# A change to a kernel

A Trainium2 kernel in raw Bass. Each change is traced through the code before it is run; then its result is given, and at the end why.

## The inputs

From the reference program:

~~~python
D_MODEL = 1024
BATCH = 1
SEQ = 128
DEPTH = 2
DEC_BATCH = 1
DEC_SEQ = 512
PAST_LEN = 128
GRID_W = 64
N_BRANCH = 4
BR_W = 512
H_A = 4
DK_A = 128
DV_A = 128
CHUNK = 64
CONV_K = 3
HY_BANDS = 16
HY_EMB = 1 + 2 * HY_BANDS
HY_FF = 64
H_C = 4
DH_C = 128
WIN_R = 8
WIN_C = 16
H_D = 4
DQK_D = 64
DV_D = 128
Q_BLOCK = 128
ROPE_BASE = 10000.0
EPS = 1e-6
N_A = 4 * BR_W + 4 * H_A
N_B = 4 * BR_W
N_C = 4 * BR_W
N_D = 4 * BR_W
N_IN = N_A + N_B + N_C + N_D
kernel_name = 'hybrid_prefix_diffusion_trunk_step'
~~~

The reference program's inputs, by name, type and shape:

~~~text
x_prompt: float32 [1, 128, 1024]
x_sample: float32 [1, 512, 1024]
state_gdn: float32 [1, 2, 2, 4, 128, 128]
cache_nat_kv: float32 [1, 2, 2, 4, 128, 128]
cache_diff_kv: float32 [1, 2, 2, 4, 128, 128]
c: float32 [1, 1024]
c_ctx: float32 [1024]
w_mod: float32 [2, 1024, 3072]
b_mod: float32 [2, 3072]
g_pre: float32 [2, 1024]
g_post: float32 [2, 1024]
w_in: float32 [2, 1024, 8208]
gdn_conv: float32 [2, 3, 1536]
gdn_a_log: float32 [2, 2, 4]
gdn_dt_bias: float32 [2, 2, 4]
gdn_norm: float32 [2, 128]
hy_conv: float32 [2, 3, 1536]
hy_w1: float32 [2, 33, 64]
hy_b1: float32 [2, 64]
hy_w2: float32 [2, 64, 64]
hy_b2: float32 [2, 64]
hy_w3: float32 [2, 64, 1024]
hy_b3: float32 [2, 1024]
hy_decay: float32 [2, 1024]
hy_skip: float32 [2, 2, 512]
nat_rpb: float32 [2, 4, 15, 31]
diff_lam: float32 [2, 4, 64]
diff_norm: float32 [2, 128]
w_branch: float32 [2, 4, 512, 1024]
w_merge: float32 [2, 1024, 4096]
b_merge: float32 [2, 4096]
w_out: float32 [2, 1024, 1024]
~~~

## The kernel

This version passes the check below. Parts that the changes do not touch are left out, as marked.

~~~python
import concourse.bass as bass
from concourse import mybir
from contextlib import ExitStack
import math
import numpy as np
DEPTH, D, NT, SAMPLE, PROMPT = 2, 1024, 640, 512, 128
HALF = NT // 2
TILES, KT, HEADS, W = 5, 8, 4, 128
GRID_W, WIN_R, WIN_C = 64, 8, 16
BANDS, HY_EMB, HY_FF = 16, 33, 64
EPS = 1e-6
LEVELS = 7
SP1 = NT + 1
CONV_TILE = [0, 128, 256, 384, 513]
BIAS_W = 14 * GRID_W
RING, SPLITS = 2, 2
MOD_RING = 4
UNIT, MERGE_BLOCKS = 4, 12
MOD_BLOCKS, BRANCH_BLOCKS, OUT_BLOCKS = 24, HEADS * UNIT + MERGE_BLOCKS, 8
BRANCH_PROJ = HEADS * UNIT + 8
SPLIT_BLOCKS = 4 * BRANCH_BLOCKS + OUT_BLOCKS
# ... lines 22 to 26 left out
def program(nc, I, O):
    f32, f32r, u8 = mybir.dt.float32, mybir.dt.float32r, mybir.dt.uint8
    ALU, ACT, AX = mybir.AluOpType, mybir.ActivationFunctionType, mybir.AxisListType
    ctx = ExitStack()
    with ctx:
        def sb(name, shape, dt=f32):
            return ctx.enter_context(nc.sbuf_tensor(name, [shape[0], int(np.prod(shape[1:]))], dt))
# ... lines 34 to 40 left out
        h_hi_v, h_lo_v = view(h_hi, KT, NT), view(h_lo, KT, NT)
# ... lines 42 to 49 left out
        tmp640 = sb("tmp640", [128, NT])
# ... lines 51 to 55 left out
        swap = sb("swap", [128, 128])
        dist = sb("dist", [128, TILES])
        neg_half = sb("neg_half", [128, 16])
# ... lines 59 to 68 left out
        lam_s = sb("lam_s", [128, 8])
# ... lines 70 to 78 left out
        stat = sb("stat", [128, 64])
        AREA = 16800
        area = sb("area", [128, AREA])
        class Area:
            def __init__(self, at=0):
                self.at = at
            def take(self, *dims):
                n = int(np.prod(dims))
                v = view(area, *dims, at=self.at)
                self.at += n
                assert self.at <= AREA, self.at
                return v
        psum_a = [ctx.enter_context(nc.psum_tensor(f"proj{i}", [128, 1024], f32)) for i in range(2)]
        M = ctx.enter_context(nc.psum_tensor("mix", [128, 2048], f32))
# ... lines 93 to 100 left out
            def at(self, layer, n):
                return layer * (self.per * self.step) + n * self.step + self.first
        def held(eng):
            eng.sem_inc(passed[eng.engine.name], 1)
        def per_unit(name, k=1, step=1, first=0):
            return Signal(name, HEADS * k, step=step, first=first)
        raw_in = [Signal(f"raw_in{s}", MOD_BLOCKS // MOD_RING + (SPLIT_BLOCKS // RING if s < RING else 0), step=16)
                  for s in range(MOD_RING)]
        hi_ready = Signal("weight_hi_ready", SPLIT_BLOCKS, first=RING)
        lo_ready = Signal("weight_lo_ready", SPLIT_BLOCKS, first=RING)
        block_done = Signal("block_done", SPLIT_BLOCKS, first=SPLITS)
        proj_taken = Signal("proj_taken", 4 * BRANCH_PROJ + OUT_BLOCKS, first=2)
# ... lines 113 to 117 left out
        rope_in = [Signal(f"rope_in{i}", 1, step=16) for i in range(2)]
# ... lines 119 to 152 left out
        A_s_out, A_stored = per_unit("A_s_out", step=16), per_unit("A_stored")
        A_o, A_ot, A_y = per_unit("A_o"), per_unit("A_ot"), per_unit("A_y")
        B_const = [Signal(f"B_const{i}", 1, step=16) for i in range(4)]
        B_conv = per_unit("B_conv", 3)
        B_win, B_filt_mm, B_filt = per_unit("B_win"), per_unit("B_filt_mm"), per_unit("B_filt")
        B_h_mm, B_h = per_unit("B_h_mm"), per_unit("B_h")
        B_tr, B_vt, B_u, B_y0, B_inv = (per_unit(n, 2) for n in ("B_tr", "B_vt", "B_u", "B_yf", "B_inv"))
        B_z1, B_y = per_unit("B_z1"), per_unit("B_y")
        def attention(n, dma, once, each):
            return {**{k: per_unit(f"{n}_{k}", step=16) for k in dma}, **{k: per_unit(f"{n}_{k}") for k in once},
# ... lines 163 to 171 stand in the diff
        gate_diag, gate_mm, gate_bc = Signal("gate_diag", 1), Signal("gate_mm", 1), Signal("gate_bc", 1)
        y_sq, y_rn, x_new = Signal("y_sq", 1), Signal("y_rn", 1), Signal("x_new", 1)
        x_back = Signal("x_back", 1, step=16)
        x_reload = Signal("x_reload", 1, step=16)
        x_out = Signal("x_out", 0, step=16)
        pre = Area()
        x_tm = pre.take(TILES, D)
        x_n_v = pre.take(TILES, D)
# ... lines 180 to 183 left out
        end = Area(TILES * D)
# ... lines 185 to 199 left out
        X = a.take(2, TILES, 128)
# ... lines 201 to 203 left out
        S = a.take(2, 128)
# ... lines 205 to 219 left out
        bo = Area(B_over)
        vt_b, Yf, z1 = bo.take(TILES, 128), bo.take(8, 128), bo.take(NT)
        t1, t2 = view(tmp640, 4, 128), view(gate_sg_t, 4, 128)
        c_ = Area()
        qT, kT, vT, gT = c_.take(NT), c_.take(NT), c_.take(NT), c_.take(NT)
        v_t = c_.take(TILES, 128)
        k_p = c_.take(128)
        ctx_k, ctx_v = c_.take(128), c_.take(128)
        bias = c_.take(BIAS_W)
# ... lines 229 to 238 stand in the diff
            return v.rearrange("p (b c) -> p b c", b=2)
        def raw_uses(n):
            return n // RING + (MOD_BLOCKS // MOD_RING + 1)
        def base(b):
# ... lines 243 to 249 stand in the diff
        def start(eng):
            eng.wait_ge(started, 1)
        block = ctx.enter_context(nc.Block())
        @block.sync
        def _(sp):
            for s in Signal.all:
                if s.per and s.first:
                    sp.sem_inc(s.sem, s.first)
            sp.drain().then_inc(started, 1)
            start(sp)
            with sp.Fori(0, DEPTH) as layer:
                def load(slot, src):
                    sp.dma_start(raw[:, slot, :, :], src.rearrange("p (k c) -> p k c", k=KT)).then_inc(raw_in[slot].sem, raw_in[slot].step)
# ... lines 263 to 290 left out
        def _(pool):
            P = nc.gpsimd
            start(pool)
            for dst, src in ((ident, I["ident"]), (ones, I["ones"]), (tri_t, I["tri"]), (strict_t, I["strict"]),
                             (level_in, I["level"]), (swap, I["swap"]), (dist, I["dist"]), (small_t, I["small"]),
                             (vecs_t, I["vecs"]), (cond_raw, I["cond"])):
                pool.dma_start(dst[:, :], src).then_inc(consts_in.sem, 16)
            P.memset(neg_half[:, :], -0.5).then_inc(exponent_set.sem, exponent_set.step)
            pool.dma_start(x_tm[:, 0:4, :], I["x_sample"].rearrange("(t p) d -> p t d", p=128)).then_inc(x_in.sem, x_in.step)
            pool.dma_start(x_tm[:, 4, :], I["x_prompt"]).then_inc(x_in.sem, x_in.step)
            pool.dma_start(O["x"][0:SAMPLE, :], I["x_sample"]).then_inc(x_out.sem, 16)
            pool.dma_start(O["x"][SAMPLE:NT, :], I["x_prompt"]).then_inc(x_out.sem, 16)
            pool.wait_ge(x_out.sem, 32)
# ... lines 304 to 313 stand in the diff
                pool.dma_start(hy_w12[0:HY_FF, :], I["w12"][layer, :, :]).then_inc(layer_in2[2].sem, layer_in2[2].step)
                pool.dma_start(feat[:, :], I["feat"]).then_inc(layer_in2[3].sem, layer_in2[3].step)
                power(layer, x_sq, 1, x_rn, 5)
                pool.wait_ge(h_ready.sem, h_ready.at(layer, KT))
                held(pool)
                pool.wait_ge(hid_sin.sem, hid_sin.at(layer, 2))
                held(pool)
                P.memset(pad, 0.0).then_inc(pad_zero.sem, pad_zero.step)
                with pool.Fori(0, HEADS) as h:
# ... lines 323 to 325 left out
                    pool.dma_start(S, I["state"][layer, h, :, :].rearrange("p (a b) -> p a b", a=2)).then_inc(A_s_in.sem, A_s_in.step)
# ... lines 327 to 349 left out
                with pool.Fori(0, HEADS) as h:
                    pool.wait_ge(C["y"].sem, C["y"].at(layer, h))
                    held(pool)
                    pool.dma_start(ctx_k, I["nat_kT"][layer, h, :, :]).then_inc(C["in0"].sem, C["in0"].step)
                    pool.dma_start(ctx_v, I["nat_v"][layer, h, :, :]).then_inc(C["in1"].sem, C["in1"].step)
                    pool.dma_start(bias, I["bias"][layer, h, :, :]).then_inc(C["in2"].sem, C["in2"].step)
                    pool.wait_ge(C["vt"].sem, C["vt"].at(layer, h + 1))
                    held(pool)
                    pool.dma_start(O["nat"][layer, 0, h, :, :], k_p).then_inc(C["kv0"].sem, C["kv0"].step)
                    pool.dma_start(O["nat"][layer, 1, h, :, :], v_t[:, 4, :]).then_inc(C["kv1"].sem, C["kv1"].step)
                    pool.wait_ge(C["kv0"].sem, C["kv0"].at(layer, h + 1))
                    held(pool)
                    pool.wait_ge(C["kv1"].sem, C["kv1"].at(layer, h + 1))
                    held(pool)
                    P.drain().then_inc(C["stored"].sem, C["stored"].step)
                pool.wait_ge(C["y"].sem, C["y"].at(layer, HEADS))
# ... lines 366 to 386 stand in the diff
                power(layer, y_sq, 1, y_rn, 5)
                pool.wait_ge(x_new.sem, x_new.at(layer, 1))
                held(pool)
                pool.dma_start(O["x"].rearrange("(t p) d -> p t d", p=128), x_tm).then_inc(x_back.sem, x_back.step)
                pool.wait_ge(x_back.sem, x_back.at(layer, 1))
                held(pool)
        @block.tensor
        def _(pe):
# ... lines 395 to 397 left out
            def mm(out, l, r, start=True, stop=True):
                return T.matmul(out, l, r, start=start, stop=stop)
            def tr(out, src):
                return T.transpose(out, src, ident[:, :])
            def product(static, act_hi, act_lo, kts, w0, out, part=None):
                s = static % SPLITS
                pairs = ((w_hi, act_hi), (w_hi, act_lo), (w_lo, act_hi))
                for k in part or range(kts):
                    for j, (w, t) in enumerate(pairs):
                        a, z = (k == 0 and j == 0), (k == kts - 1 and j == 2)
                        mm(out[:, 0:HALF], w[:, s, w0 + k, :], t[:, k, 0:HALF], a, z)
                        last = mm(out[:, 512:512 + HALF], w[:, s, w0 + k, :], t[:, k, HALF:NT], a, z)
                return last
            def project(layer, n, p, static, pstatic, parts=None):
# ... lines 412 to 418 left out
                def piece(i):
                    last = product(*args, part=range(i * KT // parts, (i + 1) * KT // parts))
                    if i == parts - 1:
                        last.then_inc(block_done.sem, block_done.step)
                return piece
            with pe.Fori(0, DEPTH) as layer:
# ... lines 425 to 459 left out
                for k in range(KT):
                    cols = slice(16 * k, 16 * k + 16)
# ... lines 462 to 466 left out
                piece = project(layer, 0, 0, 0, 0, 4)
# ... lines 468 to 484 left out
                def unit(b, h, j, parts=None):
                    return project(layer, h * UNIT + (base(b) + j), h * UNIT + (pbase(b) + j), j, j, parts)
                pe.wait_ge(ab_done.sem, ab_done.at(layer, 1))
                held(pe)
                with pe.Fori(0, HEADS) as h:
# ... lines 490 to 498 left out
                    piece = unit(0, h, 4, 4)
# ... lines 500 to 621 left out
                with pe.Fori(0, HEADS) as h:
# ... lines 623 to 628 left out
                    piece = unit(1, h, 3, 2)
# ... lines 630 to 654 left out
                with pe.Fori(0, HEADS) as h:
# ... lines 656 to 661 left out
                    tr(M[:, 1664:1792], kT[:, SAMPLE:NT]).then_inc(C["tr"].sem, C["tr"].step)
                    for i in range(3):
                        pe.wait_ge(C[f"in{i}"].sem, C[f"in{i}"].at(layer, h + 1))
                    def scores(m):
                        if m:
                            pe.wait_ge(C["mx"].sem, C["mx"].at(layer, h * 5 + m))
                        q = qT[:, 128 * m:128 * m + 128]
                        if m < 4:
                            mm(M[:, 0:512], q, kT[:, 0:SAMPLE])
                            mm(M[:, 512:640], q, ctx_k).then_inc(C["s"].sem, C["s"].step)
                        else:
                            mm(M[:, 512:640], q, kT[:, SAMPLE:NT]).then_inc(C["s"].sem, C["s"].step)
                    scores(0)
                    unit(2, h, 3)
                    pe.wait_ge(C["vt"].sem, C["vt"].at(layer, h + 1))
                    for m in range(5):
                        if m < 4:
                            scores(m + 1)
                        if m < 4:
                            if m % 2 == 0:
                                piece = unit(2, h, 4 + m // 2, 2)
                            piece(m % 2)
                        pe.wait_ge(C["pn"].sem, C["pn"].at(layer, h * 5 + (m + 1)))
                        if m:
                            pe.wait_ge(C["pt"].sem, C["pt"].at(layer, h * 5 + m))
                        for t in range(0 if m < 4 else 4, TILES):
                            last = tr(M[:, 1024 + 128 * t:1152 + 128 * t], s_buf[:, m % 2, 128 * t:128 * t + 128])
                        last.then_inc(C["pt_mm"].sem, C["pt_mm"].step)
                    pe.wait_ge(C["pt"].sem, C["pt"].at(layer, h * 5 + 5))
                    pe.wait_ge(C["mx"].sem, C["mx"].at(layer, h * 5 + 5))
                    for t in range(TILES):
# ... lines 693 to 748 stand in the diff
                    if n == 0:
                        pe.wait_ge(merged_step.sem, merged_step.at(layer, 32))
                    if n >= 2:
                        pe.wait_ge(ytm.sem, ytm.at(layer, n - 1))
                    for t in range(TILES):
                        last = tr(M[:, 1024 * (n % 2) + 128 * t:1024 * (n % 2) + 128 * t + 128],
                                  y_cm[:, n % 2, 128 * t:128 * t + 128])
                    last.then_inc(yt_mm.sem, yt_mm.step)
                pe.wait_ge(gate_diag.sem, gate_diag.at(layer, 1))
                pe.wait_ge(proj_taken.sem, proj_taken.at(layer, pbase(4)))
# ... lines 759 to 769 left out
        def _(act):
            A = nc.scalar
# ... lines 772 to 774 left out
            def copy(out, x, scale=1.0):
                return A.activation(out, x, ACT.Copy, scale=scale)
            def split_hi(layer, n, static):
                r, s = static % RING, static % SPLITS
                act.wait_ge(raw_in[r].sem, raw_in[r].at(layer, raw_uses(n)))
                act.wait_ge(block_done.sem, block_done.at(layer, n - SPLITS + 1))
                copy(w_hi[:, s, :, :], raw[:, r, :, :]).then_inc(hi_ready.sem, hi_ready.step)
            def taken(instruction):
                instruction.then_inc(proj_taken.sem, proj_taken.step)
            act.wait_ge(x_in.sem, 2 * x_in.step)
            with act.Fori(0, DEPTH) as layer:
                def rows(g):
# ... lines 787 to 835 left out
                def unit_hi(b, h, j):
                    split_hi(layer, h * UNIT + (base(b) + j), j)
# ... lines 838 to 875 left out
                def merge(b):
                    def pair(i, q, ahead=True):
                        n = i * 6 + (base(b) + HEADS * UNIT + 3 * q)
                        step = i * 4 + (8 * b + 2 * q)
                        for s in range(2):
                            act.wait_ge(block_done.sem, block_done.at(layer, n + s + 1))
                            act.wait_ge(merged_step.sem, merged_step.at(layer, step + s - 1))
                            taken(A.activation(halves(gate_sg[:, s, :]), banks(psum_a[s]), ACT.Sigmoid,
                                               bias=vecs[:, layer, bass.ds(i * 4 + (V_BMERGE + 8 * b + 2 * q + s), 1)]))
# ... lines 885 to 918 left out
                def evacuate(b, X_, h):
                    for j, dst in enumerate((qT, kT, vT)):
                        taken(copy(halves(dst), banks(head_block(b, h, j)), (128.0 if b == 2 else 64.0) ** -0.5 if j == 0 else 1.0))
                    act.wait_ge(X_["tr"].sem, X_["tr"].at(layer, h + 1))
                    act.wait_ge(X_["stored"].sem, X_["stored"].at(layer, h))
                    copy(v_t, M[:, 1024:1664].rearrange("p (t c) -> p t c", t=5))
                    copy(k_p, M[:, 1664:1792]).then_inc(X_["vt"].sem, X_["vt"].step)
                def gate(b, X_, h):
                    p = head_block(b, h, 3)
                    act.wait_ge(X_["y"].sem, X_["y"].at(layer, h))
                    taken(A.activation(halves(gT), banks(p), ACT.Silu))
                with act.Fori(0, HEADS) as h:
                    evacuate(2, C, h)
                    def probs(m):
                        act.wait_ge(C["mx"].sem, C["mx"].at(layer, h * 5 + (m + 1)))
                        cols = slice(0 if m < 4 else SAMPLE, NT)
                        A.activation(s_buf[:, m % 2, cols], s_buf[:, m % 2, cols], ACT.Exp, bias=stat[:, m:m + 1],
                                               accum_out=stat[:, 8 + m:9 + m]).then_inc(C["p"].sem, C["p"].step)
                    probs(0)
                    gate(2, C, h)
                    for m in range(5):
                        if m < 4:
                            probs(m + 1)
                        act.wait_ge(C["pt_mm"].sem, C["pt_mm"].at(layer, h * 5 + (m + 1)))
                        if m < 4:
                            copy(PT[:, :, 128 * m:128 * m + 128], M[:, 1024:1664].rearrange("p (t c) -> p t c", t=5)).then_inc(C["pt"].sem, C["pt"].step)
                        else:
                            copy(PTp, M[:, 1536:1664]).then_inc(C["pt"].sem, C["pt"].step)
                        if m in (1, 3):
# ... lines 948 to 976 stand in the diff
                copy(gate_b[:, 1, :], psum_a[1][:, :]).then_inc(gate_bc.sem, gate_bc.step)
                for n in range(OUT_BLOCKS):
                    act.wait_ge(block_done.sem, block_done.at(layer, base(4) + n + 1))
                    if n >= 2:
                        act.wait_ge(yt_mm.sem, yt_mm.at(layer, n - 1))
                    taken(copy(halves(y_cm[:, n % 2, :]), banks(psum_a[n % 2])))
                    if n < OUT_BLOCKS - 2:
                        split_hi(layer, base(4) + n + 2, n + 2)
                act.wait_ge(ytm.sem, ytm.at(layer, OUT_BLOCKS))
                held(act)
                for t in range(TILES):
                    A.drain()
# ... lines 989 to 991 left out
        def _(dve):
# ... lines 993 to 999 left out
            def mul(out, a_, b_):
                return tt(out, a_, b_, ALU.mult)
            def add(out, a_, b_):
                return tt(out, a_, b_, ALU.add)
            def fence():
                held(dve)
                dve.drain()
            def over(v, *shape):
                return v.to_broadcast([128, *shape])
            def per_tile(cols):
                return over(cols.unsqueeze(2), TILES, 128)
            def all_tiles(mask):
                return over(mask.unsqueeze(1), TILES, 128)
            def split_lo(layer, n, static):
                r, s = static % RING, static % SPLITS
                dve.wait_ge(raw_in[r].sem, raw_in[r].at(layer, raw_uses(n)))
                dve.wait_ge(hi_ready.sem, hi_ready.at(layer, n + 1))
                tt(w_lo[:, s, :, :], raw[:, r, :, :], w_hi[:, s, :, :].bitcast(f32), ALU.subtract).then_inc(lo_ready.sem, lo_ready.step)
            def split_y(h, sig):
                fence()
                V.tensor_copy(y_hi[:, h, :], tmp640[:, :])
                fence()
                tt(y_lo[:, h, :], tmp640[:, :], y_hi[:, h, :].bitcast(f32), ALU.subtract).then_inc(sig.sem, sig.step)
            def unit_lo(layer, b, h, j):
                split_lo(layer, h * UNIT + (base(b) + j), j)
            def rms(layer, tile, sq, ss, rn, n_ss, done):
                mul(sq, tile, tile)
                fence()
                V.tensor_reduce(stat[:, 0:5], sq, AX.X, ALU.add)
                fence()
                V.tensor_scalar(stat[:, 0:5], stat[:, 0:5], 1.0 / 128, EPS, ALU.mult, ALU.add).then_inc(ss.sem, ss.step)
                dve.wait_ge(rn.sem, rn.at(layer, n_ss))
                mul(tile, tile, per_tile(stat[:, 0:5])).then_inc(done.sem, done.step)
            with dve.Fori(0, DEPTH) as layer:
# ... lines 1034 to 1310 left out
                with dve.Fori(0, HEADS) as h:
# ... lines 1312 to 1316 left out
                            dve.wait_ge(C["pt_mm"].sem, C["pt_mm"].at(layer, h * 5 + (m - 1)))
# ... lines 1318 to 1322 left out
                        V.tensor_reduce(stat[:, m:m + 1], s if m < 4 else s[:, SAMPLE:NT], AX.X, ALU.max, negate=True).then_inc(C["mx"].sem, C["mx"].step)
                    logits(0)
                    unit_lo(layer, 2, h, 5)
                    for m in range(5):
# ... lines 1327 to 1329 left out
                        V.reciprocal(stat[:, 16 + m:17 + m], stat[:, 8 + m:9 + m])
                        fence()
                        cols = slice(0 if m < 4 else SAMPLE, NT)
                        V.tensor_scalar(s_buf[:, m % 2, cols], s_buf[:, m % 2, cols], stat[:, 16 + m:17 + m], None, ALU.mult).then_inc(C["pn"].sem, C["pn"].step)
                        if m in (2, 4):
                            unit_lo(layer, 2, h, 5 + m // 2)
                    dve.wait_ge(C["pv"].sem, C["pv"].at(layer, h + 1))
                    fence()
# ... lines 1338 to 1390 stand in the diff
                for n in range(OUT_BLOCKS):
                    if n < OUT_BLOCKS - 2:
                        split_lo(layer, base(4) + n + 2, n + 2)
                    dve.wait_ge(yt_mm.sem, yt_mm.at(layer, n + 1))
                    V.tensor_copy(y_tm[:, :, 128 * n:128 * n + 128],
                                         M[:, 1024 * (n % 2):1024 * (n % 2) + NT].rearrange("p (t c) -> p t c", t=5)).then_inc(ytm.sem, ytm.step)
                dve.wait_ge(y_ss.sem, y_ss.at(layer, 1))
                V.tensor_scalar(stat[:, 0:5], stat[:, 0:5], 1.0 / D, EPS, ALU.mult, ALU.add).then_inc(y_sq.sem, y_sq.step)
# ... lines 1399 to 1405 left out
def layouts(x):
    f = lambda n: np.ascontiguousarray(np.asarray(x[n]))
    A = np.ascontiguousarray
# ... lines 1409 to 1419 left out
    rows = lambda v: np.broadcast_to(v.reshape(1, DEPTH, -1), (128, DEPTH, v.size // DEPTH))
# ... lines 1421 to 1436 left out
    nat, diff = f("cache_nat_kv")[0], f("cache_diff_kv")[0]
# ... lines 1438 to 1444 left out
    bias = np.concatenate([half(1), half(0)], 2)
# ... lines 1446 to 1499 left out
def kernel(**inputs):
# ... lines 1501 to 1505 left out
    I = {k[3:]: nc.dram_tensor(k, v.shape, mybir.dt.from_np(v.dtype), kind="ExternalInput").ap() for k, v in arrays.items()}
    f32 = mybir.dt.float32
    shapes = {"x": (NT, D), "state": (DEPTH, HEADS, 128, 256), "nat": (DEPTH, 2, HEADS, 128, 128), "diff": (DEPTH, 2, HEADS, 128, 128)}
    O = {k: nc.dram_tensor(f"out_{k}", s, f32, kind="ExternalOutput").ap() for k, s in shapes.items()}
# ... lines 1510 to 1514 left out
~~~

## The check

Each version is built for the chip and then run in the instruction-level simulator with its race detector on. The run must end, and the outputs must be finite and agree with the reference within bounds. A version can fail by a data race, a semaphore race, a deadlock, NaN or inf, wrong values, a read of memory that it has not written, or a refusal by the build. The simulator fills memory that was never written with NaN and refuses most reads of bytes that still belong to an earlier tile.

## Change 1, to the kernel above

~~~diff
--- before.py
+++ after.py
@@ -163,9 +163,10 @@
                     **{k: per_unit(f"{n}_{k}", 5) for k in each}}
         C = attention("C", ("in0", "in1", "in2", "kv0", "kv1"), ("tr", "vt", "pv", "y", "stored"),
                       ("s", "mx", "p", "pn", "pt_mm", "pt"))
-        Dd = attention("D", ("in0", "in1", "kv0", "kv1"), ("tr", "vt", "rope", "ss", "rn", "on", "ot", "y", "stored"),
+        Dd = attention("D", ("in0", "in1", "kv0", "kv1"), ("tr", "vt", "rope", "ss", "rn", "on", "ot", "ox", "y", "stored"),
                        ("s", "p", "pn", "pt_mm", "pt", "pv", "o"))
         Dd["mx"] = per_unit("D_mx", 10)
+        Dd["sw"] = per_unit("D_sw", 4, step=16)
         br_mm, merged_step = Signal("branch_mm", 16), Signal("merged_step", 32, first=2)
         m_split = Signal("merged_split", KT)
         yt_mm, ytm = Signal("y_t", OUT_BLOCKS), Signal("y_tm", OUT_BLOCKS)
@@ -229,10 +230,16 @@
         s_buf = c_.take(4, NT)
         PT = c_.take(TILES, 512)
         PTp = c_.take(128)
-        d_o = c_.take(TILES, 128)
-        d_sq = c_.take(NT)
-        cosT, sinT = c_.take(512), c_.take(512)
-        rope_tmp = c_.take(512)
+        d_ = Area()
+        D_qk, D_g, D_v = ([d_.take(*dims) for _ in range(2)] for dims in ((2, NT), (NT,), (TILES + 1, 128)))
+        D_ck, D_cv = ([d_.take(128) for _ in range(2)] for _ in range(2))
+        D_vT, D_sw = d_.take(NT), d_.take(2, 512)
+        D_p = d_.take(2, 2, NT)
+        D_PT = d_.take(TILES + 1, 128)
+        d_o = d_.take(TILES, 128)
+        d_sq = d_.take(NT)
+        cosT, sinT = d_.take(512), d_.take(512)
+        D_STAT = 56
         def banks(p, at=0):
             return p[:, at:at + 1024].rearrange("p (b c) -> p b c", b=2)[:, :, 0:HALF]
         def halves(v):
@@ -243,7 +250,10 @@
             return b * BRANCH_BLOCKS
         def pbase(b):
             return b * BRANCH_PROJ
-        D_scores = (psum_a[1][:, 0:NT], M[:, 1024:1024 + NT])
+        D_scores = (M[:, 0:NT], M[:, 1024:1024 + NT])
+        D_six = M[:, :].rearrange("p (b c) -> p b c", b=2)[:, :, NT:1024]
+        D_tile = [M[:, x:x + 128] for x in (640, 768, 896, 1664, 1792, 1920)]
+        D_pv = D_tile[TILES]
         AB_AT, GC_AT = 1664, 1792
         N_CONST = 10 * 16
         started = ctx.enter_context(nc.semaphore("started"))
@@ -304,10 +314,10 @@
             pool.wait_ge(consts_in.sem, N_CONST)
             pool.wait_ge(level_cast.sem, 1)
             pool.wait_ge(exponent_set.sem, 1)
-            def power(layer, start_sig, n_wait, done_sig, cols):
+            def power(layer, start_sig, n_wait, done_sig, cols, at=0):
                 pool.wait_ge(start_sig.sem, start_sig.at(layer, n_wait))
                 held(pool)
-                P.tensor_tensor(stat[:, 0:cols], stat[:, 0:cols], neg_half[:, 0:cols], ALU.pow).then_inc(done_sig.sem, done_sig.step)
+                P.tensor_tensor(stat[:, at:at + cols], stat[:, at:at + cols], neg_half[:, 0:cols], ALU.pow).then_inc(done_sig.sem, done_sig.step)
             with pool.Fori(0, DEPTH) as layer:
                 pool.dma_start(lam_in[:, :], I["lam"][layer, :, :].to_broadcast([128, 256])).then_inc(layer_in2[0].sem, layer_in2[0].step)
                 pool.dma_start(ab_w[:, :], I["ab_w"][layer, :, :]).then_inc(layer_in2[1].sem, layer_in2[1].step)
@@ -366,21 +376,35 @@
                 held(pool)
                 pool.dma_start(cosT, I["cos"]).then_inc(rope_in[0].sem, rope_in[0].step)
                 pool.dma_start(sinT, I["sin"]).then_inc(rope_in[1].sem, rope_in[1].step)
-                with pool.Fori(0, HEADS) as h:
-                    pool.wait_ge(Dd["y"].sem, Dd["y"].at(layer, h))
+                def D_context(h):
+                    pool.wait_ge(Dd["y"].sem, Dd["y"].at(layer, max(h - 1, 0)))
                     held(pool)
-                    pool.dma_start(ctx_k, I["diff_kT"][layer, h, :, :]).then_inc(Dd["in0"].sem, Dd["in0"].step)
-                    pool.dma_start(ctx_v, I["diff_v"][layer, h, :, :]).then_inc(Dd["in1"].sem, Dd["in1"].step)
+                    pool.dma_start(D_ck[h % 2], I["diff_kT"][layer, h, :, :]).then_inc(Dd["in0"].sem, Dd["in0"].step)
+                    pool.dma_start(D_cv[h % 2], I["diff_v"][layer, h, :, :]).then_inc(Dd["in1"].sem, Dd["in1"].step)
+                def D_swap(h):
+                    pool.wait_ge(proj_taken.sem, proj_taken.at(layer, h * UNIT + (pbase(3) + 2)))
+                    held(pool)
+                    pool.wait_ge(Dd["rope"].sem, Dd["rope"].at(layer, h))
+                    held(pool)
+                    for r in range(4):
+                        pool.dma_start(D_sw[32 * r:32 * r + 32], D_qk[h % 2][32 * (r ^ 1):32 * (r ^ 1) + 32, :, 0:SAMPLE]).then_inc(Dd["sw"].sem, Dd["sw"].step)
+                D_context(0)
+                D_swap(0)
+                for h in range(HEADS):
                     pool.wait_ge(Dd["vt"].sem, Dd["vt"].at(layer, h + 1))
                     held(pool)
-                    pool.dma_start(O["diff"][layer, 0, h, :, :], k_p).then_inc(Dd["kv0"].sem, Dd["kv0"].step)
-                    pool.dma_start(O["diff"][layer, 1, h, :, :], v_t[:, 4, :]).then_inc(Dd["kv1"].sem, Dd["kv1"].step)
+                    pool.dma_start(O["diff"][layer, 0, h, :, :], D_v[h % 2][:, TILES, :]).then_inc(Dd["kv0"].sem, Dd["kv0"].step)
+                    pool.dma_start(O["diff"][layer, 1, h, :, :], D_v[h % 2][:, 4, :]).then_inc(Dd["kv1"].sem, Dd["kv1"].step)
+                    if h < HEADS - 1:
+                        D_context(h + 1)
                     pool.wait_ge(Dd["kv0"].sem, Dd["kv0"].at(layer, h + 1))
                     held(pool)
                     pool.wait_ge(Dd["kv1"].sem, Dd["kv1"].at(layer, h + 1))
                     held(pool)
                     P.drain().then_inc(Dd["stored"].sem, Dd["stored"].step)
-                    power(layer, Dd["ss"], h + 1, Dd["rn"], 5)
+                    if h < HEADS - 1:
+                        D_swap(h + 1)
+                    power(layer, Dd["ss"], h + 1, Dd["rn"], 5, D_STAT)
                 pool.wait_ge(Dd["y"].sem, Dd["y"].at(layer, HEADS))
                 held(pool)
                 pool.dma_start(x_tm, O["x"].rearrange("(t p) d -> p t d", p=128)).then_inc(x_reload.sem, x_reload.step)
@@ -693,56 +717,116 @@
                         mm(M[:, 0:512], v_t[:, t, :] if t < 4 else ctx_v, PT[:, t, :], t == 0, t == 4)
                     mm(M[:, 512:640], v_t[:, 4, :], PTp).then_inc(C["pv"].sem, C["pv"].step)
                 merge(2, C["y"])
-                with pe.Fori(0, HEADS) as h:
-                    unit(3, h, 2)
-                    pe.wait_ge(Dd["y"].sem, Dd["y"].at(layer, h))
-                    pe.wait_ge(merged_step.sem, merged_step.at(layer, 24))
+                def eighths(b, u0, first, end):
+                    for e in range(first, end):
+                        u, i = u0 + e // KT, e % KT
+                        n, p = base(b) + u, pbase(b) + u
+                        if i == 0:
+                            pe.wait_ge(hi_ready.sem, hi_ready.at(layer, n + 1))
+                            pe.wait_ge(lo_ready.sem, lo_ready.at(layer, n + 1))
+                            pe.wait_ge(proj_taken.sem, proj_taken.at(layer, p - 1))
+                        last = product(u, h_hi_v, h_lo_v, KT, 0, psum_a[u % 2], part=(i,))
+                        if i == KT - 1:
+                            last.then_inc(block_done.sem, block_done.step)
+                def D_values(h):
                     pe.wait_ge(proj_taken.sem, proj_taken.at(layer, h * UNIT + (pbase(3) + 3)))
-                    mm(M[:, 0:512], swap[:, :], qT[:, 0:SAMPLE])
-                    mm(M[:, 512:1024], swap[:, :], kT[:, 0:SAMPLE])
+                    if h:
+                        pe.wait_ge(Dd["o"].sem, Dd["o"].at(layer, h * 5))
+                        pe.wait_ge(Dd["p"].sem, Dd["p"].at(layer, h * 5 + 1))
                     for t in range(TILES):
-                        tr(M[:, 1024 + 128 * t:1152 + 128 * t], vT[:, 128 * t:128 * t + 128])
-                    tr(M[:, 1664:1792], kT[:, SAMPLE:NT]).then_inc(Dd["tr"].sem, Dd["tr"].step)
-                    for i in range(2):
-                        pe.wait_ge(Dd[f"in{i}"].sem, Dd[f"in{i}"].at(layer, h + 1))
-                    unit(3, h, 3)
-                    pe.wait_ge(proj_taken.sem, proj_taken.at(layer, h * UNIT + (pbase(3) + 4)))
-                    pe.wait_ge(Dd["rope"].sem, Dd["rope"].at(layer, h + 1))
-                    pe.wait_ge(Dd["vt"].sem, Dd["vt"].at(layer, h + 1))
-                    def scores(m):
-                        if m:
-                            pe.wait_ge(Dd["p"].sem, Dd["p"].at(layer, h * 5 + m))
-                        for i in range(2):
-                            rows = slice(64 * i, 64 * i + 64)
-                            q = qT[rows, 128 * m:128 * m + 128]
+                        tr(D_tile[t], D_vT[:, 128 * t:128 * t + 128])
+                    tr(D_pv, D_qk[h % 2][:, 1, SAMPLE:NT]).then_inc(Dd["tr"].sem, Dd["tr"].step)
+                def D_score(h, m):
+                    i = h * 5 + m
+                    if m == 0:
+                        pe.wait_ge(Dd["rope"].sem, Dd["rope"].at(layer, h + 1))
+                        pe.wait_ge(Dd["in0"].sem, Dd["in0"].at(layer, h + 1))
+                    if i:
+                        pe.wait_ge(Dd["p"].sem, Dd["p"].at(layer, i))
+                    if i >= 2:
+                        pe.wait_ge(Dd["o"].sem, Dd["o"].at(layer, i - 1))
+                    if m == 1 or i == 0:
+                        pe.wait_ge(Dd["vt"].sem, Dd["vt"].at(layer, h + 1))
+                    for j in range(2):
+                        rows = slice(64 * j, 64 * j + 64)
+                        q, k = D_qk[h % 2][rows, 0, 128 * m:128 * m + 128], D_qk[h % 2][rows, 1, :]
+                        if m < 4:
+                            mm(D_scores[j][:, 0:SAMPLE], q, k[:, 0:SAMPLE])
+                        last = mm(D_scores[j][:, SAMPLE:NT], q, D_ck[h % 2][rows, :] if m < 4 else k[:, SAMPLE:NT])
+                    last.then_inc(Dd["s"].sem, Dd["s"].step)
+                def D_turn(h, m):
+                    i = h * 5 + m
+                    pe.wait_ge(Dd["pn"].sem, Dd["pn"].at(layer, i + 1))
+                    if m < 4 or h < HEADS - 1:
+                        pe.wait_ge(Dd["p"].sem, Dd["p"].at(layer, i + 2))
+                    if m == 0 and h:
+                        pe.wait_ge(Dd["ox"].sem, Dd["ox"].at(layer, h))
+                    if m == 0:
+                        pe.wait_ge(Dd["vt"].sem, Dd["vt"].at(layer, h + 1))
+                    for t in range(0 if m < 4 else 4, TILES):
+                        last = tr(D_tile[t], D_p[:, i % 2, 0, 128 * t:128 * t + 128])
+                    last.then_inc(Dd["pt_mm"].sem, Dd["pt_mm"].step)
+                def D_mix(h, m):
+                    i = h * 5 + m
+                    if m == 0:
+                        pe.wait_ge(Dd["in1"].sem, Dd["in1"].at(layer, h + 1))
+                    if m:
+                        pe.wait_ge(Dd["o"].sem, Dd["o"].at(layer, i))
+                    pe.wait_ge(Dd["pt"].sem, Dd["pt"].at(layer, i + 1))
+                    first = 0 if m < 4 else 4
+                    for t in range(first, TILES):
+                        v = D_cv[h % 2] if (t == 4 and m < 4) else D_v[h % 2][:, t, :]
+                        last = mm(D_pv, D_PT[:, t, :], v, t == first, t == 4)
+                    last.then_inc(Dd["pv"].sem, Dd["pv"].step)
+                def D_out(h):
+                    pe.wait_ge(Dd["on"].sem, Dd["on"].at(layer, h + 1))
+                    if h < HEADS - 1:
+                        pe.wait_ge(Dd["p"].sem, Dd["p"].at(layer, h * 5 + 7))
+                    for t in range(TILES):
+                        last = tr(D_tile[t], d_o[:, t, :])
+                    last.then_inc(Dd["ot"].sem, Dd["ot"].step)
+                unit(3, 0, 2)
+                unit(3, 0, 3)
+                pe.wait_ge(merged_step.sem, merged_step.at(layer, 24))
+                D_values(0)
+                D_score(0, 0)
+                for h in range(HEADS):
+                    last_head = h == HEADS - 1
+                    def fill(first, end):
+                        eighths(3, 4 * h + 4, first, end)
+                    D_score(h, 1)
+                    fill(0, 3)
+                    if h:
+                        D_out(h - 1)
+                    fill(3, 5)
+                    D_turn(h, 0)
+                    fill(5, 7)
+                    D_mix(h, 0)
+                    fill(7, 8)
+                    for m in range(1, 5):
+                        if m < 4:
+                            D_score(h, m + 1)
+                        elif not last_head:
+                            D_score(h + 1, 0)
+                        at = 6 + 2 * m if last_head else 2 + 6 * m
+                        if not last_head:
+                            fill(at, at + 3)
+                            D_turn(h, m)
+                            fill(at + 3, at + 5 if m < 4 else at + 4)
+                            D_mix(h, m)
+                            fill(at + 5 if m < 4 else at + 4, at + 6 if m < 4 else at + 5)
+                        else:
+                            fill(at, at + 1)
+                            D_turn(h, m)
                             if m < 4:
-                                mm(D_scores[i][:, 0:SAMPLE], q, kT[rows, 0:SAMPLE])
-                            last = mm(D_scores[i][:, SAMPLE:NT], q, ctx_k[rows, :] if m < 4 else kT[rows, SAMPLE:NT])
-                        last.then_inc(Dd["s"].sem, Dd["s"].step)
-                    scores(0)
-                    piece = unit(3, h, 4, 4)
-                    for m in range(5):
-                        if m < 4:
-                            scores(m + 1)
-                            piece(m)
-                        pe.wait_ge(Dd["pn"].sem, Dd["pn"].at(layer, h * 5 + (m + 1)))
-                        if m:
-                            pe.wait_ge(Dd["o"].sem, Dd["o"].at(layer, h * 5 + m))
-                        first = 0 if m < 4 else 4
-                        for t in range(first, TILES):
-                            last = tr(M[:, 128 * t:128 * t + 128], s_buf[:, 2 * (m % 2), 128 * t:128 * t + 128])
-                        last.then_inc(Dd["pt_mm"].sem, Dd["pt_mm"].step)
-                        pe.wait_ge(Dd["pt"].sem, Dd["pt"].at(layer, h * 5 + (m + 1)))
-                        for t in range(first, TILES):
-                            v = ctx_v if (t == 4 and m < 4) else v_t[:, t, :]
-                            last = mm(M[:, NT:NT + 128], PT[:, t, 0:128], v, t == first, t == 4)
-                        last.then_inc(Dd["pv"].sem, Dd["pv"].step)
-                    pe.wait_ge(Dd["p"].sem, Dd["p"].at(layer, h * 5 + 5))
-                    unit(3, h, 5)
-                    pe.wait_ge(Dd["on"].sem, Dd["on"].at(layer, h + 1))
-                    for t in range(TILES):
-                        last = tr(M[:, 128 * t:128 * t + 128], d_o[:, t, :])
-                    last.then_inc(Dd["ot"].sem, Dd["ot"].step)
+                                fill(at + 1, at + 2)
+                            D_mix(h, m)
+                    if last_head:
+                        fill(15, 16)
+                    else:
+                        D_values(h + 1)
+                        fill(31, 32)
+                D_out(HEADS - 1)
                 merge(3, Dd["y"])
                 def back(n):
                     pe.wait_ge(proj_taken.sem, proj_taken.at(layer, pbase(4) + n + 1))
@@ -948,29 +1032,71 @@
                             unit_hi(2, h, 6 + m // 2)
                 merge(2)
                 act.wait_ge(C["stored"].sem, C["stored"].at(layer, HEADS))
-                with act.Fori(0, HEADS) as h:
-                    evacuate(3, Dd, h)
-                    gate(3, Dd, h)
-                    def probs(m):
-                        if m >= 2:
-                            act.wait_ge(Dd["pt_mm"].sem, Dd["pt_mm"].at(layer, h * 5 + (m - 1)))
-                        cols = slice(0 if m < 4 else SAMPLE, NT)
-                        for i in range(2):
-                            act.wait_ge(Dd["mx"].sem, Dd["mx"].at(layer, h * 10 + (2 * m + i + 1)))
-                            last = A.activation(s_buf[:, 2 * (m % 2) + i, cols], D_scores[i][:, cols], ACT.Exp,
-                                                bias=stat[:, 2 * m + i:2 * m + i + 1], accum_out=stat[:, 16 + 2 * m + i:17 + 2 * m + i])
-                        last.then_inc(Dd["p"].sem, Dd["p"].step)
-                    probs(0)
+                def D_hi(u):
+                    split_hi(layer, base(3) + u, u)
+                def D_block(u):
+                    act.wait_ge(block_done.sem, block_done.at(layer, base(3) + u + 1))
+                    return banks(psum_a[u % 2])
+                def D_take(h, j):
+                    p = D_block(h * UNIT + j)
+                    if j < 2:
+                        taken(copy(halves(D_qk[h % 2][:, j, :]), p, 64.0 ** -0.5 if j == 0 else 1.0))
+                    elif j == 2:
+                        taken(copy(halves(D_vT), p))
+                    else:
+                        taken(A.activation(halves(D_g[h % 2]), p, ACT.Silu))
+                def D_values(h):
+                    act.wait_ge(Dd["tr"].sem, Dd["tr"].at(layer, h + 1))
+                    if h >= 2:
+                        act.wait_ge(Dd["stored"].sem, Dd["stored"].at(layer, h - 1))
+                    copy(D_v[h % 2].rearrange("p (b t) c -> p b (t c)", b=2), D_six).then_inc(Dd["vt"].sem, Dd["vt"].step)
+                def D_probs(h, m):
+                    i = h * 5 + m
+                    if i >= 2:
+                        act.wait_ge(Dd["pt_mm"].sem, Dd["pt_mm"].at(layer, i - 1))
+                    cols = slice(0 if m < 4 else SAMPLE, NT)
+                    for j in range(2):
+                        act.wait_ge(Dd["mx"].sem, Dd["mx"].at(layer, 2 * i + j + 1))
+                        last = A.activation(D_p[:, i % 2, j, cols], D_scores[j][:, cols], ACT.Exp,
+                                            bias=stat[:, 2 * m + j:2 * m + j + 1], accum_out=stat[:, 16 + 2 * m + j:17 + 2 * m + j])
+                    last.then_inc(Dd["p"].sem, Dd["p"].step)
+                def D_turned(h, m):
+                    i = h * 5 + m
+                    act.wait_ge(Dd["pt_mm"].sem, Dd["pt_mm"].at(layer, i + 1))
+                    if i:
+                        act.wait_ge(Dd["pv"].sem, Dd["pv"].at(layer, i))
+                    if m < 4:
+                        copy(D_PT.rearrange("p (b t) c -> p b (t c)", b=2), D_six).then_inc(Dd["pt"].sem, Dd["pt"].step)
+                    else:
+                        copy(D_PT[:, 4, :], D_tile[4]).then_inc(Dd["pt"].sem, Dd["pt"].step)
+                for j in range(4):
+                    D_take(0, j)
+                    if j >= 2:
+                        D_hi(j + 2)
+                D_values(0)
+                D_probs(0, 0)
+                for h in range(HEADS):
+                    last_head = h == HEADS - 1
                     for m in range(5):
-                        act.wait_ge(Dd["pt_mm"].sem, Dd["pt_mm"].at(layer, h * 5 + (m + 1)))
-                        if m:
-                            act.wait_ge(Dd["pv"].sem, Dd["pv"].at(layer, h * 5 + m))
-                        f = 0 if m < 4 else 4
-                        copy(PT[:, f:TILES, 0:128], M[:, 128 * f:NT].rearrange("p (t c) -> p t c", c=128)).then_inc(Dd["pt"].sem, Dd["pt"].step)
                         if m < 4:
-                            probs(m + 1)
-                    unit_hi(3, h, 6)
-                    unit_hi(3, h, 7)
+                            D_probs(h, m + 1)
+                        elif not last_head:
+                            D_probs(h + 1, 0)
+                        D_turned(h, m)
+                        if last_head and m == 0:
+                            D_block(16)
+                            D_hi(18)
+                        if not last_head and m in (0, 2, 3):
+                            j = max(m - 1, 0)
+                            D_take(h + 1, j)
+                            D_hi(4 * h + 6 + j)
+                    if last_head:
+                        D_block(17)
+                        D_hi(19)
+                    else:
+                        D_values(h + 1)
+                        D_take(h + 1, 3)
+                        D_hi(4 * h + 9)
                 merge(3)
                 act.wait_ge(gate_mm.sem, gate_mm.at(layer, 1))
                 copy(gate_b[:, 0, :], psum_a[0][:, :])
@@ -1338,53 +1464,80 @@
                     mul(tmp640[:, :], M[:, 0:NT], gT)
                     split_y(h, C["y"])
                 merge(2)
-                with dve.Fori(0, HEADS) as h:
-                    unit_lo(layer, 3, h, 4)
-                    dve.wait_ge(rope_in[0].sem, rope_in[0].at(layer, 1))
-                    dve.wait_ge(rope_in[1].sem, rope_in[1].at(layer, 1))
-                    dve.wait_ge(Dd["tr"].sem, Dd["tr"].at(layer, h + 1))
-                    for i, x_ in enumerate((qT, kT)):
-                        mul(rope_tmp, M[:, 512 * i:512 * i + 512], sinT)
-                        mul(x_[:, 0:SAMPLE], x_[:, 0:SAMPLE], cosT)
-                        fence()
-                        last = add(x_[:, 0:SAMPLE], x_[:, 0:SAMPLE], rope_tmp)
-                        if i == 0:
-                            fence()
-                    last.then_inc(Dd["rope"].sem, Dd["rope"].step)
-                    unit_lo(layer, 3, h, 5)
-                    def maxima(m):
-                        dve.wait_ge(Dd["s"].sem, Dd["s"].at(layer, h * 5 + (m + 1)))
-                        first = 0 if m < 4 else SAMPLE
-                        for i in range(2):
-                            V.tensor_reduce(stat[:, 2 * m + i:2 * m + i + 1], D_scores[i][:, first:NT], AX.X, ALU.max,
-                                            negate=True).then_inc(Dd["mx"].sem, Dd["mx"].step)
-                    def weigh(m):
-                        dve.wait_ge(Dd["pv"].sem, Dd["pv"].at(layer, h * 5 + (m + 1)))
-                        V.tensor_scalar(d_o[:, m, :], M[:, NT:NT + 128], stat[:, 32 + 2 * m:33 + 2 * m], None, ALU.mult).then_inc(Dd["o"].sem, Dd["o"].step)
-                    maxima(0)
+                def D_lo(u):
+                    split_lo(layer, base(3) + u, u)
+                def D_rope(h):
+                    dve.wait_ge(Dd["sw"].sem, Dd["sw"].at(layer, 4 * h + 4))
+                    qk = D_qk[h % 2][:, :, 0:SAMPLE]
+                    mul(D_sw, D_sw, over(sinT.unsqueeze(1), 2, SAMPLE))
+                    mul(qk, qk, over(cosT.unsqueeze(1), 2, SAMPLE))
+                    fence()
+                    add(qk, qk, D_sw).then_inc(Dd["rope"].sem, Dd["rope"].step)
+                def D_max(h, m):
+                    i = h * 5 + m
+                    dve.wait_ge(Dd["s"].sem, Dd["s"].at(layer, i + 1))
+                    first = 0 if m < 4 else SAMPLE
+                    for j in range(2):
+                        V.tensor_reduce(stat[:, 2 * m + j:2 * m + j + 1], D_scores[j][:, first:NT], AX.X, ALU.max,
+                                        negate=True).then_inc(Dd["mx"].sem, Dd["mx"].step)
+                def D_combine(h, m):
+                    i = h * 5 + m
+                    dve.wait_ge(Dd["p"].sem, Dd["p"].at(layer, i + 1))
+                    first = 0 if m < 4 else SAMPLE
+                    sums, rec = stat[:, 16 + 2 * m:18 + 2 * m], stat[:, 32 + 2 * m:34 + 2 * m]
+                    p0, p1 = (D_p[:, i % 2, j, first:NT] for j in range(2))
+                    V.reciprocal(rec, sums)
+                    fence()
+                    V.scalar_tensor_tensor(stat[:, 48 + m:49 + m], sums[:, 0:1], rec[:, 1:2], lam_s[:, 4:5], ALU.mult, ALU.mult)
+                    fence()
+                    V.scalar_tensor_tensor(p0, p1, stat[:, 48 + m:49 + m], p0, ALU.mult, ALU.add).then_inc(Dd["pn"].sem, Dd["pn"].step)
+                def D_weigh(h, m):
+                    i = h * 5 + m
+                    dve.wait_ge(Dd["pv"].sem, Dd["pv"].at(layer, i + 1))
+                    V.tensor_scalar(d_o[:, m, :], D_pv, stat[:, 32 + 2 * m:33 + 2 * m], None, ALU.mult).then_inc(Dd["o"].sem, Dd["o"].step)
+                def D_out(h):
+                    dve.wait_ge(Dd["ot"].sem, Dd["ot"].at(layer, h + 1))
+                    fence()
+                    for c, at in ((slice(0, 384), 640), (slice(384, NT), 1664)):
+                        last = V.scalar_tensor_tensor(tmp640[:, c], M[:, at:at + c.stop - c.start], lam_s[:, 5:6], D_g[h % 2][:, c], ALU.mult, ALU.mult)
+                    last.then_inc(Dd["ox"].sem, Dd["ox"].step)
+                    split_y(h, Dd["y"])
+                for i in range(2):
+                    dve.wait_ge(rope_in[i].sem, rope_in[i].at(layer, 1))
+                D_rope(0)
+                D_max(0, 0)
+                for h in range(HEADS):
+                    last_head = h == HEADS - 1
                     for m in range(5):
-                        dve.wait_ge(Dd["p"].sem, Dd["p"].at(layer, h * 5 + (m + 1)))
-                        first = 0 if m < 4 else SAMPLE
-                        sums, rec = stat[:, 16 + 2 * m:18 + 2 * m], stat[:, 32 + 2 * m:34 + 2 * m]
-                        p0, p1 = s_buf[:, 2 * (m % 2), first:NT], s_buf[:, 2 * (m % 2) + 1, first:NT]
-                        V.reciprocal(rec, sums)
-                        fence()
-                        V.scalar_tensor_tensor(stat[:, 48 + m:49 + m], sums[:, 0:1], rec[:, 1:2], lam_s[:, 4:5], ALU.mult, ALU.mult)
-                        fence()
-                        V.scalar_tensor_tensor(p0, p1, stat[:, 48 + m:49 + m], p0, ALU.mult, ALU.add).then_inc(Dd["pn"].sem, Dd["pn"].step)
+                        if m or not h:
+                            D_combine(h, m)
                         if m:
-                            weigh(m - 1)
+                            D_weigh(h, m - 1)
+                        if m < (3 if last_head else 4):
+                            D_lo(4 * h + 4 + m)
                         if m < 4:
-                            maxima(m + 1)
-                    weigh(4)
-                    fence()
-                    rms(layer, d_o, d_sq.rearrange("p (t c) -> p t c", t=5), Dd["ss"], Dd["rn"], h + 1, Dd["on"])
-                    unit_lo(layer, 3, h, 6)
-                    dve.wait_ge(Dd["ot"].sem, Dd["ot"].at(layer, h + 1))
-                    fence()
-                    V.scalar_tensor_tensor(tmp640[:, :], M[:, 0:NT], lam_s[:, 5:6], gT, ALU.mult, ALU.mult)
-                    split_y(h, Dd["y"])
-                    unit_lo(layer, 3, h, 7)
+                            D_max(h, m + 1)
+                        elif not last_head:
+                            D_max(h + 1, 0)
+                        if m == 0 and h:
+                            D_out(h - 1)
+                        if m == 3 and not last_head:
+                            D_rope(h + 1)
+                    D_weigh(h, 4)
+                    fence()
+                    ss = stat[:, D_STAT:D_STAT + 5]
+                    sq = d_sq.rearrange("p (t c) -> p t c", t=5)
+                    mul(sq, d_o, d_o)
+                    fence()
+                    V.tensor_reduce(ss, sq, AX.X, ALU.add)
+                    fence()
+                    V.tensor_scalar(ss, ss, 1.0 / 128, EPS, ALU.mult, ALU.add).then_inc(Dd["ss"].sem, Dd["ss"].step)
+                    if not last_head:
+                        D_combine(h + 1, 0)
+                    dve.wait_ge(Dd["rn"].sem, Dd["rn"].at(layer, h + 1))
+                    mul(d_o, d_o, per_tile(ss)).then_inc(Dd["on"].sem, Dd["on"].step)
+                D_lo(19)
+                D_out(HEADS - 1)
                 mul(diag, over(ident[:, :].unsqueeze(1), 16, 128),
                     over(gate_post_t[:, :].unsqueeze(2), 16, 128)).then_inc(gate_diag.sem, gate_diag.step)
                 merge(3)
~~~

### Trace

1. Hunks, in order.
- Signals: `Dd` gains "ox" (4 per layer) and `Dd["sw"]` (16 per layer, step 16). `in0` and `in1` stay one semaphore each.
- Area: the D branch gets its own `Area()` from 0, with two buffers each for `D_qk`, `D_g`, `D_v`, `D_ck`, `D_cv`.
- PSUM: `D_scores` moves to M 0:640 and 1024:1664. `D_tile` uses 640, 768, 896, 1664, 1792, 1920, and `D_pv` is 1920.
- Pool: `power` gains `at`. `D_context` and `D_swap` run ahead, and the swap becomes four DMAs.
- PE: `eighths`, `D_values`, `D_score`, `D_turn`, `D_mix` and `D_out` are pipelined across heads.
- ACT: `D_take`, `D_values`, `D_probs`, `D_turned` and `D_hi` replace the old loop.
- DVE: `D_rope`, `D_max`, `D_combine`, `D_weigh`, `D_out`, `D_lo`, with statistics in `stat[:, 56:61]`.

2. Area. The running ends are `D_qk` 2560, `D_g` 3840, `D_v` 5376, `D_ck` and `D_cv` 5888, `D_vT` 6528, `D_sw` 7552, `D_p` 10112, `D_PT` 10880, `d_o` 11520, `d_sq` 12160, and tables 13184. That is below 16800. `stat` has 64 columns and 56+5=61 fits. The `x_tm` reload at 0:5120 waits `Dd["y"]` for all heads, after the last `D_g` read.

3. Weight splits. ACT does hi 4, 5, then for h=0 6,7,8 and 9; h=1 10..13; h=2 14..17; last head 18, 19. DVE does lo 4..7, 8..11, 12..15, then 16, 17, 18 and 19. Each appears once and in order. `D_hi(4)` needs blocks through 2, and it follows `D_take(0, 2)`. In `eighths`, u=4 waits `proj_taken.at(layer, p - 1)`, so the projection two back in the same `psum_a` buffer is taken. Each block's eight parts run i=0..7 in order. Closed.

4. Swap DMAs. `D_swap(h)` waits for q and k taken (4h+2) and rope count h. Four DMAs add 64, and `D_rope` waits `.at(layer, 4 * h + 4)`, the full total. The next batch follows rope h, so no wait is for part of a batch in flight. Whether the sign of the rotation sits in `sinT` or in `swap` is decided in lines left out.

5. Context DMAs, pool queue, layer 0.
- `D_context(0)` waits y count 0 and issues `D_ck[0]` with +16 on `in0`, and `D_cv[0]` with +16 on `in1`.
- `D_swap(0)` follows, then head 0 waits `Dd["vt"].at(layer, 1)`.
- It issues the two stores, and then `if h < HEADS - 1: D_context(h + 1)`.
- `D_context(1)` waits `Dd["y"].at(layer, max(h - 1, 0))` with h=1, count 0, already true.
- It issues `D_ck[1]` and `D_cv[1]`, again on `in0` and `in1`.

Is the first `in0` DMA known to be complete by then? The last non-trivial gate is vt count 1. ACT raises it after `tr` count 1; PE raises `tr` in `D_values(0)`, which waits only `proj_taken`. Nothing in that chain waits `in0` or `in1`. The first wait on `in0` is in `D_score(0, 0)`, issued after `D_values(0)` and after the rope wait. The kv0 and kv1 waits stand after `D_context(h + 1)`.

6. Consequence in numbers. PE waits `in0` >= 16 in layer 0 before reading `D_ck[0]`. DMA 0 and DMA 1 may both be in flight, each posting up to 16 single increments. Sixteen can be reached by a mixture. Does the shared Pool queue settle it? The Trainium skill's DMA page says DMAs through one engine or queue are not ordered in completion, and that two in-flight DMAs sharing one semaphore can satisfy a wait before the first has landed. The buffers differ by h % 2, but the semaphore does not. This may be a semaphore race on `in0`.

7. Same question for `in1`. `D_mix(0, 0)` waits `in1` count 1, even later. At `D_context(2)`, y count 1 comes from DVE `D_out(0)` after PE `D_out(0)`, which follows `D_score(1, 0)` and its `in0` count 2 wait: `in0` is ordered there. But `D_mix(1, 0)`, which waits `in1` count 2, comes after PE `D_out(0)`, so that wait does not order `in1` there. The removed loop waited y count h, after the PE waits of the earlier head, so that protection went with it.

8. PSUM in a middle trip, h=1, m=2, i=7. `D_score(1, 3)` is index 8: it waits p 8 and o 7, so exp 7 and weigh 6 are over before banks are rewritten. `D_turn` waits pn 8 and p 9, so exp 8 has left banks 1 and 3. ACT reads `D_six` after pt_mm, and `D_mix` waits pt 8. DVE weighs 7 after combine 8, hence after exp 8. Ordered.

9. Head boundary. `D_weigh(h, 4)` follows `D_max(h + 1, 0)` and might meet exp j=1 in bank 3. It waits pv, and the mix follows `D_turn(h, 4)`, which for h<3 waits p 5h+6. Closed. `D_out(h - 1)` on PE waits p 5h+2, and `D_turn(h, 0)` waits ox before rewriting those tiles. Closed.

10. Last trip, h=3, m=4, i=19. No `D_score` is issued, so its o wait is absent. `D_turn(3, 4)` waits only pn 20, then transposes into 1792:1920, bank 3. DVE raises pn in `D_combine(3, 4)` and only then does `D_weigh(3, 3)`, reading `D_pv` at 1920:2048, also bank 3. PE waits o 19 only in `D_mix(3, 4)`, after the transpose. Nothing orders that write and that read. The skill's PSUM page makes this a collision even on disjoint columns.

11. Buffers. `D_p[i % 2]` is rewritten after pt_mm i-1, so turn i-2 has read it. `D_PT` waits pv i. `D_g[(h + 1) % 2]` is rewritten after pt_mm of turn (h, 0), itself after ox h. `d_o` is rewritten at weigh (h+1, 0), after the pv that follows PE `D_out(h)`. `D_v` at h>=2 waits stored h-1. These close.

12. Weighing. Two suspects stand: the shared `in0`/`in1` semaphores with two loads in flight, from head 0 of layer 0, and the bank 3 conflict at head 3. No cycle of waits was found. The semaphore fault is structural and is met first, so a semaphore race is the expected failure, with the bank conflict as the alternative should the first go unreported.

Verdict before the run: it fails with a semaphore race (chance of passing: 8 in 100).

### Result

The version failed with a data race.

~~~text
PsumBankConflict: PSUM bank conflict (core 0): DVE READ(mix) and the earlier PE WRITE(mix) both use PSUM bank 7, partitions 0-31, and nothing orders them: the earlier instruction is PE instruction #7220 and engine DVE is only synchronized with PE instructions through #7213.
Prior Instruction I-6082 :  PE Matmult wait:S[D_pn]>=R[PE_tmp_6054] out=[dt.float32@mix_set+1792:[[2048, 128], [1, 128]]] in=[dt.float32@ident_set:[[128, 128], [1, 128]], dt.float32@area_set+9344:[[16800, 128], [1, 128]]] start_tensor_calc=True stop_tensor_calc=True is_transpose=True tile_size=(128, 128) tile_position=(0, 0)  update:S[D_pt_mm]++1
Current Instruction I-11721 : DVE TensorScalarPtr wait:S[D_pv]>=R[DVE_tmp_11692] out=[dt.float32@area_set+11264:[[16800, 128], [1, 128]]] in=[dt.float32@mix_set+1920:[[2048, 128], [1, 128]], dt.float32@stat_set+38:[[64, 128], [1, 1]]] op0=AluOpType.mult reverse0=False op1=AluOpType.bypass reverse1=False apply_transpose=False is_tensor_scalar_addr=False is_scalar_tensor_tensor=False is_tensor_tensor_scan=False negate_second_output=False  update:S[D_o]++1
~~~

## Trying a fix

Step 10 found this: PE `wait:S[D_pn]` writing `mix_set+1792` is `D_turn(3, 4)`; DVE reading `mix_set+1920` is a `D_weigh`, consistent with `D_weigh(3, 3)`; both lie in bank 7. PE needs `o` 19 first. The patch also orders the shared `in0`/`in1` loads of steps 5 to 7.

~~~diff
--- before.py
+++ after.py
@@ -378,4 +378,7 @@
                 pool.dma_start(sinT, I["sin"]).then_inc(rope_in[1].sem, rope_in[1].step)
                 def D_context(h):
+                    for i in range(2):
+                        pool.wait_ge(Dd[f"in{i}"].sem, Dd[f"in{i}"].at(layer, h))
+                        held(pool)
                     pool.wait_ge(Dd["y"].sem, Dd["y"].at(layer, max(h - 1, 0)))
                     held(pool)
@@ -760,4 +763,6 @@
                     if m < 4 or h < HEADS - 1:
                         pe.wait_ge(Dd["p"].sem, Dd["p"].at(layer, i + 2))
+                    else:
+                        pe.wait_ge(Dd["o"].sem, Dd["o"].at(layer, i))
                     if m == 0 and h:
                         pe.wait_ge(Dd["ox"].sem, Dd["ox"].at(layer, h))
~~~

The `else` runs only at head 3, m=4. `D_weigh(3, 3)` raises `o` 19 after `pv` 19, which PE has already issued, so no cycle arises. `D_context(h)` waits for loads already issued, and its next increments follow the counted ones. Both waits add no count and no space. The remaining risk is a later fault in the merge, in layer 1 or in left-out lines, such as the rotation's sign. Chance of passing: 84 in 100.

The patched version passed the check.

The pass confirms that the o 19 wait orders the reported pair, and it cures that fault; it was not run on a chip. No run tested the `in0`/`in1` hunk alone. That hunk gives up having two heads' context loads in flight together; one semaphore per `h % 2` would keep them. The forecast's "Both waits add no count" holds for the waits alone: each new `held(pool)` beside them adds one increment to the Pool's `passed` semaphore.

## Why change 1 failed

Decisive is the rule on the Trainium skill's PSUM page: two engines must not touch one bank and quadrant at once, even on disjoint columns. The removed loop was protected because, for every m above 0, it waited `Dd["o"]` at `h * 5 + m` before its transposes. On a chip the overlap could raise `PSUM_COLLISION` and corrupt the read; not run.

The trace in hindsight. Step 10 found the reported pair correctly. Step 12 went wrong: "The semaphore fault is structural and is met first". It assumed, without checking, that the checker reports two Pool loads sharing one semaphore first, and it ranked by program time. The failing run reported the bank conflict at head 3 instead. The printed code did show that the bank pair has no ordering at all at i=19.

Steps 5 to 7 missed a cover: PE waits `rope` before `in0` and `in1`, and DVE raises `rope` only after the full `sw` count. The DMA page says two in-flight DMAs on one semaphore can meet a wait early, and there no printed wait separates the first two loads, but the `sw` DMAs follow the first loads on the same Pool queue, and the page has each engine's increment land after that engine's earlier writes. The patched version orders the two loads as well, but since it changes both places at once, its pass does not show that this was needed. This was not run on a chip.

Step 8 is right: `D_score` for index i+1 waits o i before `D_turn` of index i on PE, so the weighing of i-1 is over before the tiles are rewritten. The p i+2 wait orders the same pair a second time, through the `D_max` of index i+1. Step 10 named the absent `D_score` wait at i=19; the p wait is absent there too, as its "waits only pn 20" implies.

To carry over. When a pipelined loop gives a wait an exception for its last trip, check which access of another engine, read or write, to the same PSUM bank and quadrant that wait was also ordering, and whether a remaining wait stands before the access that must come later. A suspected hazard on shared DMA semaphores is not by itself evidence that the checker reports it first.
